# A change to a kernel

A Trainium2 kernel in raw Bass. Each change is traced through the code before it is run; then its result is given, and at the end why.

## The inputs

From the reference program:

~~~python
D_MODEL = 1024
BATCH = 1
SEQ = 512
DEPTH = 1
GRID_W = 64
CTX_LEN = 256
MIX_WIDTH = D_MODEL
HG_WIDTH = MIX_WIDTH // 2
HG_HEADS = 4
HG_KDIM = 128
HG_KEYS = HG_HEADS * HG_KDIM
HG_VDIM = HG_WIDTH // HG_HEADS
SC_WIDTH = MIX_WIDTH - HG_WIDTH
CONV_W = 3
CHUNK = 32
N_EXPERTS = 16
EC_CAPACITY = 2
EXPERT_DFF = 2 * D_MODEL
N_MOD = 6
EPS = 1e-6
IN_COLS = 3 * HG_KEYS + 2 * HG_WIDTH + 3 * SC_WIDTH
PLE_DIM = 256
NSA_HEADS = 8
NSA_GROUPS = 2
NSA_HPG = NSA_HEADS // NSA_GROUPS
HEAD_DIM = 64
CMP_LEN = 32
CMP_STRIDE = 16
CMP_HIDDEN = 256
SEL_LEN = 64
SEL_TOP = 16
WINDOW = 512
Q_BLOCK = 128
FORCE_SCORE = 1e4
CONV_CH = 512
CONV_WIDTH = 31
D_FF = 2816
FFN_CONV_WIDTH = 3
NEG = -1e30
NSA_Q = NSA_HEADS * HEAD_DIM
NSA_KV = 3 * 2 * NSA_GROUPS * HEAD_DIM
NSA_GATE = 3 * NSA_HEADS
CONV_IN = 2 * CONV_CH
MERGE = 2 * D_MODEL
N_IN = NSA_Q + NSA_KV + NSA_GATE + CONV_IN + MERGE
_drawn_inputs = setup_inputs
def setup_inputs(seed=0):
    out = dict(first_inputs(seed))
    for name, value in second_inputs(seed + 1).items():
        if name != "x":
            out[name + "_2"] = value
    return out
def setup_inputs(seed=0):
    import zlib
    import numpy as np
    out = dict(_drawn_inputs(seed))
    spreads = {}
    factors = {'ctx': 7.592,
     'c_ctx': 8.0,
     'norm_mix': 4.583,
     'norm_ffn': 7.118,
     'hg_norm': 8.0,
     'g_mix_2': 2.791,
     'cmp_pos_k_2': 24.063,
     'cmp_pos_v_2': 22.939,
     'conv_b_2': 4.027,
     'conv_ln_g_2': 2.899,
     'conv_ln_b_2': 8.0,
     'b_conv_out_2': 4.956,
     'ffn_conv_b_2': 4.112,
     'g_ple_2': 27.463}
    for name, (base, spread) in spreads.items():
        noise = np.random.default_rng([zlib.crc32(name.encode()), seed]).standard_normal(out[name].shape)
        drawn = base * np.exp(spread * noise) if base else spread * noise
        out[name] = jnp.asarray(drawn.astype(out[name].dtype))
    for name, factor in factors.items():
        out[name] = (out[name] * factor).astype(out[name].dtype)
    return out
~~~

## The kernel

This version passes the check below. Parts that the changes do not touch are left out, as marked.

~~~python
from contextlib import ExitStack
import concourse.bass as bass
from concourse import mybir
F32 = mybir.dt.float32
F32R = mybir.dt.float32r
I32 = mybir.dt.int32
ALU = mybir.AluOpType
ACT = mybir.ActivationFunctionType
AX = mybir.AxisListType
P = 128
T = 512
D = 1024
SLOT = 4096
EPS = 1e-6
NEG = -1e30
DMA_SEMS = (*(f"g{i}" for i in range(6)), *(f"cg{i}" for i in range(4)), *(f"zf{i}" for i in range(4)), "x0", "x1", "rows0", "rows", "small", "ctx", "wple", *(f"scale{i}" for i in range(4)), *(f"shift{i}" for i in range(4)), "w0", "w1", "ptok", "gf", "out",
            *(f"m{i}" for i in range(9)), "mx", "my", "mg0", "mg1", "mh0", "mh1", "mq0", "mq1")
SEMS = (
    "hi", "lo_v", "pe_gla",
    "pe_pre", "pe_ada", "pe_proj", "pe_scores", "pe_scan", "pe_inter", "pe_fill", "pe_mix", "pe_route", "pe_gather",
    "pe_half", "pe_up", "pe_down", "pe_comb", "pe_sq", "pe_z", "pe_cmp", "pe_att", "pe_val", "pe_mrg", "pe_ffn", "pe_ple", "pe_fin",
    "consts", "stage0", "cp0", "acc", "a_pre", "v_pre", "adatmp", "adaR", "adaT", "uh", "hx", "ul_v",
    "a_proj", "v_proj", "a_gla", "v_gla", "state", "a_fill", "v_fill", "g_y",
    "a_mix", "v_mix", "xt", "sq", "sqs", "wsq", "a_route", "v_route", "pe_back", "xt_back", "v_gather", "a_up", "v_up", "hT", "ys",
    "a_fin1", "v_fin1", "v_norm", "u2h", "u2l_v", "a_z", "v_z", "taps", "a_cmp", "v_cmp", "a_att", "v_att", "g_att",
    "turned_a", "turned_v", "oh", "ol", "a_mrg", "v_mrg", "a_ffn", "v_ffn", "gh", "gl_v",
    "a_ple", "v_ple", "a_fin", "v_fin",
)
class Dry:
    def __getattr__(self, name):
        return self
    def __call__(self, *a, **k):
        return self
def build_program(nc, I, out):
    ctx = ExitStack()
    with ctx:
        s = {n: ctx.enter_context(nc.semaphore("s_" + n)) for n in DMA_SEMS + SEMS}
        at, bank_of, count = {}, {}, {}
        def up(ins, name, *key):
            ins.then_inc(s[name], 1)
            count[name] = at[(name, *key)] = at[name] = count.get(name, 0) + 1
        def so_far(name):
            return count.get(name, 0)
        def val(name, *key):
            return at.get((name, *key) if key else name, 1) if counting else at[(name, *key) if key else name]
# ... lines 46 to 98 left out
        small = mem(600)
# ... lines 100 to 178 left out
        lb, oml, noml = small[:, 0:8], small[:, 8:16], small[:, 16:24]
        lbm, lb0, lb1 = small[:, 24:32], small[:, 32:40], small[:, 40:48]
        top = small[0:16, 144:208]
        msrc, mT, mperm = small[:, 272:288], small[0:16, 288:416], small[:, 540:556]
        U2H, U2L = v3(memR(4096, M), 8), v3(memR(4096, M + 4096), 8)
        r1, rr = mem(512, M + 12416), mem(512, M + 19584)
        gain12, rtok, brow = small[:, 560:568], small[:, 568:572], small[:, 576:592]
        roott, rootd = small[:, 595:599], v3(resets, 4)
# ... lines 187 to 204 left out
        KC = v3(small[:, 208:272], 2)
        VC = v3(small[:, 400:528], 2)
        st = [small[:, 24 * i:24 * i + 24] for i in range(4)]
        mx, sm = small[:, 96:128], small[:, 144:176]
        rt, nrt = small[:, 572:576], small[:, 536:540]
# ... lines 210 to 215 left out
        V2H, V2L = v3(memR(4096, M + 8192), 8), v3(memR(4096, M + 13440), 8)
# ... lines 217 to 223 left out
        gh = [(memR(512, M + 21504 + 1024 * i), memR(512, M + 22016 + 1024 * i)) for i in range(4)]
        sq4 = sq3
        E = v3(own(4096, M + 28288), 4)
        sum4 = mem(512, M + 20480)
        Y = v3(mem(4096, M + 4096), 4)
        gfin = mem(1024, M + 21504)
# ... lines 230 to 236 stand in the diff
            fill_at[tile] += n
            assert fill_at[tile] <= 128
            (rows1 if tile else rows0).append((stage[r0:r0 + n, tile, :], src))
            col[name] = PT[:, tile, r0:r0 + n]
        R = "(r c) -> r c"
        lrows("c", I["c"][0].rearrange(R, c=P), 8, 0)
# ... lines 243 to 262 left out
        def cols(w, c0, n):
            def parts(slot):
                dst = slot[:, 0:8 * n].rearrange("p (k n) -> p k n", k=8)
                return [(dst, w[:, c0:c0 + n].rearrange("(k p) n -> p k n", p=P))]
# ... lines 267 to 272 left out
        def rows(w, r0, nk):
            def parts(slot):
                dst = slot[:, 0:nk * D].rearrange("p (k n) -> p k n", k=nk)
# ... lines 276 to 306 left out
        ZF, VI, ZB, QC, GC, GATEC, VC_, GATEB, WO = range(9)
# ... lines 308 to 320 left out
        PG = len(chunks)
# ... lines 322 to 372 left out
        def sync(sp):
            def load_chunk(c, pieces=None):
                for i, (dst, src) in enumerate(chunks[c][0](whole(c))):
                    if pieces and i not in pieces:
                        continue
                    sp.dma_start(dst, src).then_inc(s[{ZF: f"zf{i}", CG: f"cg{i}"}.get(c, f"w{pair[c]}")], 16)
# ... lines 379 to 385 left out
            for q in range(4):
                load_chunk(ZF, [q])
                sp.dma_start(early[q][:, SCALE], ada_part(SCALE, q)).then_inc(s[f"scale{q}"], 16)
# ... lines 389 to 397 left out
            ):
                sp.dma_start(dst, src).then_inc(s["small"], 16)
# ... lines 400 to 421 left out
            sp.wait_ge(s["v_gla"], val("v_gla", "gates", 1))
# ... lines 423 to 436 left out
            for n in (0, 1, 2, 15, *range(3, 15), *range(16, NBLK)):
                if n == 1:
                    sp.wait_ge(s["pe_inter"], val("pe_inter", 1, 3))
                    sp.wait_ge(s["a_fill"], val("a_fill"))
                    sp.wait_ge(s["v_fill"], val("v_fill"))
                    sp.wait_ge(s["g_y"], val("g_y"))
                r, src = n % 24, block(n)
                k = (r - 16) // 2
                if n == 15:
# ... lines 446 to 448 left out
                    continue
                if n == 7:
                    sp.dma_start(once_y, src[:, 0:3072]).then_inc(s["my"], 16)
                    sp.dma_start(once_z, src[:, 3072:4096]).then_inc(s["my"], 16)
                    continue
                if n in HALVED:
                    for half, z in enumerate((slice(0, 2048), slice(2048, 4096))):
                        for m in HALVES.get(n, ()):
# ... lines 457 to 459 left out
                    continue
# ... lines 461 to 475 left out
                if n < NBLK - 4:
                    sp.dma_start(moe_slot[i], src).then_inc(s[f"m{i}"], 16)
                    continue
                sp.dma_start(moe_slot[i][:, 0:2048], src[:, 0:2048]).then_inc(s[f"m{i}"], 16)
                if r % 2:
                    for name, c0, c1 in (("mg", 2048, 4096),) if k == 2 else (("mh", 2048, 3072), ("mq", 3072, 4096)):
                        for e_ in range(2):
                            src = I["w_down"][0, 14 + e_][512 * k:512 * k + 512, :].rearrange("(p r) n -> p (r n)", p=P)
                            sp.dma_start(moe_slot[SLOT_OF[n - 1 + e_]][:, c0:c1], src[:, c0:c1]).then_inc(s[f"{name}{e_}"], 16)
            for c in range(N1, NC_):
                if c < N1 + 2:
                    sp.wait_ge(s["pe_down"], val("pe_down", 7, 1 + c - N1))
                elif c != CK1 + 1:
                    sp.wait_ge(s[freed(c - 2)[0]], val(*freed(c - 2)))
                if c == PG + 1:
                    sp.dma_start(gfin, I["g_final_2"].rearrange("(a d) -> a d", a=1).to_broadcast([P, D])).then_inc(s["gf"], 16)
                if c == GA1:
                    sp.wait_ge(s["pe_att"], val("pe_att", "pT", 7, 1, 2))
# ... lines 494 to 500 stand in the diff
        def half_used(n):
            assert n < 24
            return ("pe_half", n // 8, n % 8 // 2)
        def moe_used(n):
            if n == "ple":
                return ("pe_ple", "e", 7)
            p, r = divmod(n // 2, 12)
            return ("pe_down", p, r - 8) if r >= 8 else ("pe_up", p, r // 4, r % 4)
        def freed(c):
            fixed = {ZF: ("pe_proj", "cgate", 0, 1), VI: ("pe_proj", "vctx", 1), ZB: ("pe_proj", "sigb", 3),
# ... lines 511 to 517 left out
                     PG: ("pe_ple", "pg", 3, 0), PG + 1: ("pe_ple", "pg", 3, 1)}
# ... lines 519 to 524 left out
        def tensor(pe):
# ... lines 526 to 530 left out
            def take(key, *reader):
                b = turn["order"][turn["i"] % len(turn["order"])]
                turn["i"] += 1
                after(b)
                free[b], bank_of[key] = reader, b
                return banks[b]
            def claim(b, key, *reader):
                after(b)
                free[b], bank_of[key] = reader, b
                return banks[b]
            def hold(key, *reader):
                o = take(key, *reader)
                i_ = turn["i"] % len(turn["order"])
                turn["order"] = [x_ for x_ in turn["order"][i_:] + turn["order"][:i_] if x_ != bank_of[key]]
                turn["i"] = 0
                return o
            def let_go(key):
                i_ = turn["i"] % len(turn["order"])
                turn["order"] = turn["order"][i_:] + turn["order"][:i_] + [bank_of[key]]
# ... lines 550 to 556 left out
            def three(o, wh, wl, xh, xl, first, last):
                pe.matmul(o, wh, xh, start=first, stop=False)
                pe.matmul(o, wl, xh, start=False, stop=False)
                return pe.matmul(o, wh, xl, start=False, stop=last)
# ... lines 561 to 569 left out
            def tiles(c, nk):
                n = chunks[c][1] // nk
                return (z[:, 0:nk * n].rearrange("p (k n) -> p k n", k=nk) for z in (high_part(c), low_part(c)))
# ... lines 573 to 577 left out
            def project(o, c, j, xh, xl, nk=8, m=128, ks=None):
                wh, wl = tiles(c, nk)
# ... lines 580 to 584 left out
            def project_tokens(o, c, t, xh, xl):
                wh, wl = tiles(c, 8)
                z = slice(128 * t, 128 * t + 128)
                for k in range(8):
                    weights(c, k, 8)
                    ins = three(o[:, 0:512], xh[:, k, z], xl[:, k, z], wh[:, k, :], wl[:, k, :], k == 0, k == 7)
                return ins
# ... lines 592 to 595 left out
            def ada_columns(q, a, *bs):
                key = ("ada", q)
# ... lines 598 to 601 left out
                pe.wait_ge(s[f"scale{q}" if a == SCALE else f"shift{q}"], 16)
# ... lines 603 to 633 left out
            def ctx_gate(c, d):
                wh, wl = tiles(c, 8)
                for h2 in range(2):
                    o = take(("cg", d, h2), "a_proj", "cg", d, h2)
                    pe.wait_ge(s["v_proj"], val("v_proj", "hc"))
# ... lines 639 to 645 left out
            def ctx_turned(d):
                for t in range(2):
                    o = take(("ck", d, t), "v_proj", "ck", d, t)
                    pe.wait_ge(s["v_proj"], val("v_proj", "kc", d))
                    up(turn_blocks(o, [cA[:, h, 128 * t:128 * t + 128] for h in range(4)]), "pe_proj", "ck", d, t)
            def ctx_state(d):
                o = take(("s0", d), "v_proj", "s0", d)
                pe.wait_ge(s["v_proj"], val("v_proj", "ck", d, 1))
                pe.wait_ge(s["a_proj"], val("a_proj", "vctx", 1))
# ... lines 655 to 660 left out
            wh, wl = tiles(ZF, 8)
# ... lines 662 to 711 left out
            def ada_rows():
                pe.wait_ge(s["consts"], val("consts", "ones256"))
                pe.wait_ge(s["acc"], val("acc", 31))
                for b in range(2):
                    o = claim(b, ("adaR", b), "adaR", b)
                    part = acc[:, 2048 * b:2048 * b + 2048].rearrange("p (j g m) -> p g j m", j=4, g=4)
# ... lines 718 to 740 left out
            def gla(d):
                K = gK[d]
                pe.wait_ge(s["v_gla"], val("v_gla", "gates", d))
# ... lines 744 to 755 left out
                for t in range(4):
# ... lines 757 to 761 left out
                    pe.wait_ge(s["v_gla"], val("v_gla", "sc", d, t))
# ... lines 763 to 767 left out
                def scan_products(i):
                    os_ = [(n_, take(("kv", d, n_), "state", d, n_)) for n_ in (i, i + 1) if n_ < 15]
                    if i == 0:
                        pe.wait_ge(s["v_gla"], val("v_gla", "kt", d, 2))
                        pe.wait_ge(s["a_gla"], val("a_gla", "kt", d, 3))
# ... lines 773 to 779 left out
                def from_states(q):
                    pe.wait_ge(s["state"], val("state", d, 4 * q + 2))
                    if q == 0:
                        pe.wait_ge(s["v_proj"], val("v_proj", "s0", d))
# ... lines 784 to 806 left out
            def wout(c, os_, js, ks, first, last_, *ready_key):
                wh, wl = tiles(c, 8)
                for k in ks:
                    weights(c, k, 8)
                    if k >= 4:
                        pe.wait_ge(s["g_y"], val("g_y", k - 4))
# ... lines 813 to 839 left out
            pe.wait_ge(s["small"], 64)
# ... lines 841 to 848 left out
            def route_sums(d0):
                pe.wait_ge(s["v_route"], val("v_route", "wrm"))
                for d in (d0, d0 + 1):
                    g = 64 * (d % 2)
                    pe.wait_ge(s["sq"], val("sq", 1, d, 0))
# ... lines 854 to 918 left out
            def gather(p, k):
                i = p % 2
                o = take(("xs", p, k), "v_gather", "xs", p, k)[:, 0:128]
                pe.wait_ge(s["v_gather"], val("v_gather", "sp", p, *(() if p else ("first",))))
# ... lines 923 to 934 left out
            def combine(p, d):
# ... lines 936 to 938 left out
                else:
                    pe.wait_ge(s["ys"], val("ys", p, 1 if p < 7 else 0 if d else "first"))
# ... lines 941 to 988 left out
            def ple_product(n):
# ... lines 990 to 992 left out
                pe.wait_ge(s["a_ple"], val("a_ple", "pt", 1))
# ... lines 994 to 1070 left out
            def four(c, os_, gen, xh, xl, between=()):
                wh, wl = tiles(c, 8)
# ... lines 1073 to 1088 left out
            wh, wl = tiles(CG, 8)
            cols4 = [slice(128 * j, 128 * j + 128) for j in range(4)]
            for k in range(8):
                pe.wait_ge(s["hi"], val("hi", CG, k // 2 if k else "first"))
# ... lines 1093 to 1095 left out
                pe.wait_ge(s["lo_v"], val("lo_v", CG, k // 2 if k else "first"))
# ... lines 1097 to 1105 left out
            for j in range(4):
                if j == 1:
                    for name, row in (("rr", 0), ("r1", 32)):
                        o = take((name,), "a_fin1", name)
                        pe.wait_ge(s["a_fin1"], val("a_fin1", "root"))
# ... lines 1111 to 1119 left out
            def columns(c, c0, m, i):
                o = take(("ct", i), "a_z", "ct", i)
                wh, wl = tiles(c, 8)
# ... lines 1123 to 1277 left out
            for d in range(8):
                wh, wl = tiles(WO2, 4)
# ... lines 1280 to 1304 left out
            for d in range(8):
                wh, wl = tiles(CO2, 4)
# ... lines 1307 to 1309 left out
                for i in range(4):
                    weights(CO2, i, 4)
                    ins = three(o[:, :], wh[:, i, z], wl[:, i, z], CH[:, i, :], CL[:, i, :], i == 0, i == 3)
                up(ins, "pe_mrg", "yb", d)
            up(four(WO3, [take(("wo", d), "xt", "wo", d) for d in range(4)], 0, U2H, U2L), "pe_mrg", "wo", 3)
            for j in range(4):
                o = take(("wo", 4 + j), "xt", "wo", 4 + j)
                up(project(o[:, :], WO3 + 1, j, U2H, U2L), "pe_mrg", "wo", 4 + j)
            os_ = [take(("fg" if j < 2 else "fv", j % 2), "v_ffn", "sfg" if j < 2 else "sfv", j % 2) for j in range(4)]
            up(four(UP, os_, 3, V2H, V2L, ((square_sum, 3, "a_ffn", "ln"),)), "pe_ffn", "fv", 1)
            for c in range(1, 11):
                for j in range(2):
                    t = 2 * c + j
                    for n, part in enumerate(("fg", "fv")):
                        o = take((part, t), "v_ffn", "s" + part, t)
                        up(project(o[:, :], UP + c, 2 * n + j, V2H, V2L), "pe_ffn", part, t)
            def residual_turned(t, h):
                key, reader = ("ht", t, h), ("v_ple" if h else "a_ple", "ht", t, h)
                o = take(key, *reader) if h else claim(bank_of["dn", t], key, *reader)
                pe.wait_ge(s["xt"], val("xt", "dn", 4 * h + 3))
                up(turn_blocks(o, [XT[:, 4 * h + j, 128 * t:128 * t + 128] for j in range(4)]), "pe_ple", "ht", t, h)
            for h in range(2):
                os_ = [take(("dn", 4 * h + j), "xt", "dn", 4 * h + j) for j in range(4)]
                for i, (k0, nk) in enumerate(KD):
                    c = DN + 3 * h + i
                    wh, wl = tiles(c, nk)
                    for k in range(nk):
# ... lines 1337 to 1341 left out
                        zs = [slice(128 * j, 128 * j + 128) for j in range(4)]
                        ins = three_of_four([o[:, :] for o in os_], ([wh[:, k, z] for z in zs], [wl[:, k, z] for z in zs]),
# ... lines 1344 to 1347 left out
            wh, wl = tiles(PG, 8)
            gates = [take(("pg", t, 0), "a_ple", "pg", t, 0) for t in range(4)]
            for k in range(8):
                weights(PG, k, 8)
                u2_ready(4, k)
                for t in range(4):
                    z = slice(128 * t, 128 * t + 128)
                    ins = three(gates[t][:, :], V2H[:, k, z], V2L[:, k, z], wh[:, k, :], wl[:, k, :], k == 0, k == 7)
                    if k == 7:
                        up(ins, "pe_ple", "pg", t, 0)
                if k == 5:
                    o = take(("st", 4), "a_ple", "ln")
                    pe.wait_ge(s["sqs"], val("sqs", 4, 7))
                    for t in range(4):
                        ins = pe.matmul(o[:, 2 * t:2 * t + 2], sum4[:, 128 * t:128 * t + 128], onesD[:, 0:2], start=True, stop=True)
# ... lines 1363 to 1370 stand in the diff
            def copy(o, i):
                return a.activation(o, i, ACT.Copy)
            def ada_tmp(q):
                a.wait_ge(s["pe_ada"], val("pe_ada", q))
                if q > 1:
                    a.wait_ge(s["pe_ada"], val("pe_ada", "T", q - 2))
                up(copy(adatmp[q % 2], bank("ada", q)[:, :]), "adatmp", q)
            done = {g: [] for g in range(1, 6)}
            def square(g, d, ready_key, which=0, gain=1.0):
                bufs = (sq1, sq2, sq3, sq4)[g - 1]
                k = len(done[g])
                a.wait_ge(s["xt"], val("xt", *ready_key))
# ... lines 1383 to 1385 left out
                up(a.activation(bufs[k % 2], XT[:, d, :], ACT.Square, scale=gain), "sq", g, d, which)
                done[g].append((g, d, which))
            def inverse_root(o, g, name):
                a.wait_ge(s["pe_sq"], val("pe_sq", g, 7, 0))
                up(a.activation(o, bank("st", g)[:, :], ACT.Ln, bias=epst), name, "ln")
                a.wait_ge(s[name], val(name, "ln"))
                up(a.activation(o, o, ACT.Exp, scale=-0.5), name, "rstd")
            a.wait_ge(s["consts"], val("consts", "eps"))
            a.activation(small[:, 592:593], epst, ACT.Sqrt)
            for i in range(4):
                if i % 2 == 0:
                    a.wait_ge(s[f"x{i // 2}"], 16)
                up(a.activation(xn[:, i, :], xtok[:, i, :], ACT.Square, accum_out=ss[:, i:i + 1]), "a_pre", "sqx", i)
            a.wait_ge(s["a_pre"], val("a_pre", "sqx", 3))
            up(a.activation(ss[:, 0:4], ss[:, 0:4], ACT.Sqrt, bias=epst, scale=1.0 / D), "a_pre", "rs")
# ... lines 1401 to 1405 left out
            for t in range(4):
                a.wait_ge(s["pe_pre"], val("pe_pre", "xt", t, 0))
                up(copy(XT[:, 0:4, 128 * t:128 * t + 128], v3(bank("xt", t, 0)[:, :], 4)), "a_pre", "xt", t, 0)
# ... lines 1409 to 1412 left out
            def context_root():
                a.wait_ge(s["ctx"], 16)
                a.wait_ge(s["pe_pre"], val("pe_pre", "xt", 3, 1))
                for i in range(2):
                    if i:
                        a.wait_ge(s["a_pre"], val("a_pre", "sqc", 0))
                    up(a.activation(xn[:, 3, :], ctok[:, i, :], ACT.Square, accum_out=ss[:, 4 + i:5 + i]), "a_pre", "sqc", i)
                a.wait_ge(s["a_pre"], val("a_pre", "sqc", 1))
                up(a.activation(ss[:, 4:6], ss[:, 4:6], ACT.Sqrt, bias=epst, scale=1.0 / D), "a_pre", "rc")
# ... lines 1422 to 1435 left out
            def ctx_gate(d):
# ... lines 1437 to 1443 left out
                a.wait_ge(s["a_proj"], val("a_proj", "cg", d, 1))
# ... lines 1445 to 1447 left out
                a.wait_ge(s["v_proj"], val("v_proj", "last", d))
# ... lines 1449 to 1451 left out
            def gates(d):
                K = gK[d]
                a.wait_ge(s["v_proj"], val("v_proj", "s0", 1))
                a.wait_ge(s["a_proj"], val("a_proj", "sigb" if d else "sig", 3))
# ... lines 1456 to 1462 left out
                a.wait_ge(s["v_gla"], val("v_gla", "k", d))
                if d:
                    a.wait_ge(s["pe_scores"], val("pe_scores", 0, 3))
                    a.wait_ge(s["state"], val("state", 0, 14))
# ... lines 1467 to 1483 left out
            a.wait_ge(s["v_proj"], val("v_proj", "hcm"))
# ... lines 1485 to 1523 left out
            for j in range(2):
                a.wait_ge(s["v_fill"], val("v_fill", "u", j))
                up(a.activation(ymix[:, j, :], u[:, j, :], ACT.Copy, scale=col["conv_w"][:, 4 + j:5 + j]), "a_fill", "y0", j)
            tokens(1)
            for j in range(2, 4):
                a.wait_ge(s["v_fill"], val("v_fill", "u", j))
                up(a.activation(ymix[:, j, :], u[:, j, :], ACT.Copy, scale=col["conv_w"][:, 4 + j:5 + j]), "a_fill", "y0", j)
            for j in range(4):
                a.wait_ge(s["v_fill"], val("v_fill", "yb", j))
                if j < 3:
                    a.wait_ge(s["v_fill"], val("v_fill", "y2", j + 1))
# ... lines 1535 to 1564 left out
            for t in range(4):
                for half in range(2):
                    a.wait_ge(s["pe_route"], val("pe_route", "h2", t, half))
                    up(a.activation(H2[:, t, 512 * half:512 * half + 512], bank("h2", t, half)[:, :], ACT.Copy,
                                    scale=rtok[:, t:t + 1]), "a_route", "h2", t, half)
            def ple_kept(n):
                t, h = divmod(n, 2)
                a.wait_ge(s["pe_ple"], val("pe_ple", "e", n))
                up(copy(E[:, t, 512 * h:512 * h + 512], bank("e", n)[:, :]), "a_ple", "e", n)
            for p in range(8):
# ... lines 1575 to 1584 left out
                for fc in range(5):
# ... lines 1586 to 1592 left out
                    if p == 4 and 0 < fc < 3:
                        a.wait_ge(s["pe_ple"], val("pe_ple", "pt", fc - 1))
# ... lines 1595 to 1609 left out
            for d in range(8):
                a.wait_ge(s["xt"], val("xt", "moe", 7, d))
# ... lines 1612 to 1722 left out
            for d in range(8):
# ... lines 1724 to 1731 left out
                if d == 4:
# ... lines 1733 to 1737 left out
                    for j in range(4):
                        a.wait_ge(s["v_mrg"], val("v_mrg", "xn", j))
                        up(a.activation(CO[:, j, :], CO[:, j, :], ACT.Silu, scale=col["ln_g"][:, j:j + 1],
                                        bias=col["ln_b"][:, j:j + 1]), "a_mrg", "co", j)
# ... lines 1742 to 1749 left out
            def gained(gen, d, gain, name):
                a.wait_ge(s["xt"], val("xt", name, d))
# ... lines 1752 to 1759 left out
            def centre_tap(part, o, t, n):
                a.wait_ge(s["v_ffn"], val("v_ffn", "s" + part, t))
                if t > 1:
                    a.wait_ge(s["v_ffn"], val("v_ffn", "gf", t - 2))
                up(a.activation(o, scaled_up[part], ACT.Identity, scale=col["fcw2"][:, n:n + 1],
                                bias=col["fcb"][:, n:n + 1]), "a_ffn", part, t)
# ... lines 1766 to 1781 left out
            for n in range(44):
# ... lines 1783 to 1792 left out
                if h and kk in (7, 10, 13, 16):
                    t = kk // 3 - 2
                    a.wait_ge(s["gl_v"], val("gl_v", 30 + 2 * t))
                    a.wait_ge(s["pe_ple"], val("pe_ple", "ht", t, 0))
                    up(copy(Y[:, t, 0:512], bank("ht", t, 0)[:, :]), "a_ple", "ht", t, 0)
            for d in range(4, 8):
                gained(4, d, col["g_ple"], "dn")
            for d in range(4, 8):
                square(4, d, ("dn", d))
            a_divide(a, PG + 1)
            a.wait_ge(s["pe_sq"], val("pe_sq", 4, 7, 0))
            up(a.activation(rtok4, v3(bank("st", 4)[:, 0:8], 4)[:, :, 0], ACT.Ln, bias=epst), "a_ple", "ln")
# ... lines 1805 to 1825 stand in the diff
                up(a.activation(E[:, t, 0:512], E[:, t, 0:512], ACT.Copy, scale=rfin[:, t:t + 1]), "a_fin", "o", t)
            for t in range(4):
# ... lines 1828 to 1842 stand in the diff
            def own_wait(name):
                v.wait_ge(s[name], max(1, so_far(name)))
            up(v.memset(flat(stage), 0.0), "stage0")
            v.memset(eps12[0:32, :], EPS * EPS)
            v.memset(eps12[32:64, :], EPS)
            up(v.memset(flat(CP), 0.0), "cp0")
            v.wait_ge(s["pe_pre"], val("pe_pre", "pt"))
# ... lines 1850 to 1855 left out
            def add_squares(g, d):
                v.wait_ge(s["sq"], val("sq", g, d, 0))
# ... lines 1858 to 1864 left out
            def ada_bias(q):
                v.wait_ge(s["pe_ada"], val("pe_ada", "T", q))
                v.wait_ge(s["v_pre"], val("v_pre", "pt"))
                z = slice(2 * q, 2 * q + 2)
# ... lines 1869 to 1872 left out
            for t in range(4):
                v.wait_ge(s["pe_pre"], val("pe_pre", "xt", t, 1))
                up(v.tensor_copy(XT[:, 4:8, 128 * t:128 * t + 128], v3(bank("xt", t, 1)[:, :], 4)), "v_pre", "xt", t, 1)
            def modulation(q):
                z = slice(2 * q, 2 * q + 2)
# ... lines 1878 to 1904 left out
            for q in range(4):
                ada_bias(q)
                modulation(q)
                if q == 0:
                    v.wait_ge(s["a_pre"], val("a_pre", "xt", 3, 0))
# ... lines 1910 to 1926 left out
            def ctx_gate(d):
                v.wait_ge(s["a_proj"], val("a_proj", "cln", d, 3))
# ... lines 1929 to 1932 left out
                    up(v.tensor_scalar(cA[:, h, :], cA[:, h, :], n_, o_, ALU.mult, ALU.add), "v_proj", "ck1", d, h)
                own_wait("v_proj")
                up(v.tensor_copy(last, cB[:, :, 0 if d else 255]), "v_proj", "last", d)
                v.wait_ge(s["a_proj"], val("a_proj", "cexp", d, 3))
                up(v.tensor_tensor(cA, cA, cB, ALU.mult), "v_proj", "kc", d)
# ... lines 1938 to 1957 left out
            def gates(d):
                K = gK[d]
                v.wait_ge(s["a_gla"], val("a_gla", "ln", d, 3))
# ... lines 1961 to 1968 left out
                v.wait_ge(s["a_gla"], val("a_gla", "e", d))
                up(v.tensor_tensor(gE, gE, K, ALU.mult), "v_gla", "ek", d)
                v.wait_ge(s["a_gla"], val("a_gla", "d", d))
                v.wait_ge(s["a_proj"], val("a_proj", "q", 3))
                v.tensor_tensor(gD, gD, qT, ALU.mult)
                db = dec.rearrange("p h n -> p (h n)").unsqueeze(2).to_broadcast([P, 64, 32])
                v.wait_ge(s["v_gla"], val("v_gla", "ek", d))
# ... lines 1976 to 1982 left out
            v.wait_ge(s["a_proj"], val("a_proj", "cf", 1, 1))
# ... lines 1984 to 1986 left out
            v.wait_ge(s["a_proj"], val("a_proj", "hch"))
            up(v.tensor_tensor(HCL, CF, HCH.bitcast(F32), ALU.subtract), "v_proj", "hc")
# ... lines 1989 to 2007 left out
            v.wait_ge(s["small"], 64)
            def gate_gain(t):
                v.wait_ge(s["a_proj"], val("a_proj", "gtok", t))
                up(v.tensor_tensor(v3(gtok[:, t, :], 4), v3(gtok[:, t, :], 4), grow, ALU.mult), "v_proj", "gtok", t)
            cw = col["conv_w"]
            def gated(j):
                v.wait_ge(s["pe_fill"], val("pe_fill", "v", j))
                v.wait_ge(s["a_fill"], val("a_fill", "c", j))
                up(v.tensor_tensor(u[:, j, :], bank("cv", "v", j)[:, :], u[:, j, :], ALU.mult), "v_fill", "u", j)
            def convolved(j):
                y, x_ = (z.rearrange("p (r c) -> p r c", c=64) for z in (ymix[:, j, :], u[:, j, :]))
                v.wait_ge(s["v_fill"], val("v_fill", "u", j))
                v.wait_ge(s["a_fill"], val("a_fill", "y0", j))
                up(v.scalar_tensor_tensor(out=y[:, :, 1:64], in0=x_[:, :, 0:63], scalar=cw[:, j:j + 1], in1=y[:, :, 1:64],
                                          op0=ALU.mult, op1=ALU.add), "v_fill", "y1", j)
                v.wait_ge(s["v_fill"], val("v_fill", "y1", j))
                up(v.scalar_tensor_tensor(out=y[:, :, 0:63], in0=x_[:, :, 1:64], scalar=cw[:, 8 + j:9 + j], in1=y[:, :, 0:63],
                                          op0=ALU.mult, op1=ALU.add), "v_fill", "y2", j)
            def gla(d):
# ... lines 2027 to 2038 left out
                own_wait("v_gla")
# ... lines 2040 to 2046 left out
                for i in range(16):
                    n = 15 - i if d else i
                    if i < 15:
                        prev = Sring[:, (i - 1) % 7, :, :] if i else S0[:, d, :, :]
                        if i:
                            v.wait_ge(s["state"], val("state", d, i - 1))
# ... lines 2053 to 2066 left out
                    if d and i in (3, 7, 11, 15):
                        j = i // 4
                        v.wait_ge(s["pe_fill"], val("pe_fill", "b", j))
                        v.wait_ge(s["v_fill"], val("v_fill", "y2", j))
# ... lines 2071 to 2133 left out
            v.wait_ge(s["a_route"], val("a_route", "root"))
# ... lines 2135 to 2230 left out
                    up(v.tensor_tensor(o, bank("up", p, 1, fc).rearrange("a (p k) -> a p k", k=4),
                                       stm[:, fc, :].rearrange("a (p k) -> a p k", k=4), ALU.mult), "v_up", p, fc)
# ... lines 2233 to 2240 left out
            def first_rest(key, z):
                v.wait_ge(s["hi"], val("hi", CG, key))
                up(v.tensor_tensor(low_part(CG)[:, z], whole(CG)[:, z], high_part(CG)[:, z].bitcast(F32), ALU.subtract),
                   "lo_v", CG, key)
            def weighted_squares(d):
                v.wait_ge(s["sq"], val("sq", 2, d, 0))
# ... lines 2247 to 2255 left out
            def projected_rest(d):
                v.wait_ge(s["u2h"], val("u2h", 1, d))
                v.wait_ge(s["xt"], val("xt", "moe", 7, d))
# ... lines 2259 to 2330 left out
            def scaled(o, key, m=P):
                v.wait_ge(s["pe_z"], val("pe_z", *key))
# ... lines 2333 to 2362 left out
            def scored(un, n):
# ... lines 2364 to 2367 left out
                for g in range(2):
                    for t in ([0, 1], [2], [3])[n]:
                        N, c0, j = 128 * (t + 1), 128 * (t == 1), 4 * g + t
# ... lines 2371 to 2545 left out
            def token_scaled(part, t):
                v.wait_ge(s["pe_ffn"], val("pe_ffn", *(("fv", 1) if t < 2 else (part, t))))
                if t:
                    v.wait_ge(s["v_ffn"], val("v_ffn", part, t - 1))
                up(v.tensor_tensor(scaled_up[part], bank(part, t)[:, :], rstd3, ALU.mult), "v_ffn", "s" + part, t)
            def outer_taps(part, o, t, n):
                w0, w1_ = col["fcw01"][:, n:n + 1], col["fcw01"][:, 44 + n:45 + n]
                b = scaled_up[part]
                v.wait_ge(s["a_ffn"], val("a_ffn", part, t))
                up(v.scalar_tensor_tensor(out=o[:, 1:], in0=b[:, 0:T - 1], scalar=w1_, in1=o[:, 1:], op0=ALU.mult, op1=ALU.add),
                   "v_ffn", part, t, 1)
                own_wait("v_ffn")
                up(v.scalar_tensor_tensor(out=o[:, 2:], in0=b[:, 0:T - 2], scalar=w0, in1=o[:, 2:], op0=ALU.mult, op1=ALU.add),
                   "v_ffn", part, t)
# ... lines 2560 to 2578 left out
            for n in range(44):
# ... lines 2580 to 2588 left out
                        v_divide(v, DN + 3 * h + i + 1)
                if kk == 21:
                    v.wait_ge(s["pe_ffn"], val("pe_ffn", "dn", h, 21))
                    for d in range(4 * h, 4 * h + 4):
                        up(v.tensor_tensor(XT[:, d, :], bank("dn", d)[:, :], XT[:, d, :], ALU.add), "xt", "dn", d)
            for d in range(4, 8):
                gained(4, d, col["g_ple"])
# ... lines 2596 to 2620 stand in the diff
            def second_half(t):
                v.wait_ge(s["v_fin"], val("v_fin", "r", t))
                up(v.tensor_scalar(E[:, t, 512:1024], E[:, t, 512:1024], rfin[:, t:t + 1], None, ALU.mult), "v_fin", "o", t)
            def residual_kept(t):
                v.wait_ge(s["pe_ple"], val("pe_ple", "ht", t, 1))
                up(v.tensor_copy(Y[:, t, 512:1024], bank("ht", t, 1)[:, :]), "v_ple", "ht", t, 1)
            residual_kept(0)
            for t in range(4):
                added(t, 0)
            residual_kept(1)
            for t in range(4):
# ... lines 2632 to 2649 stand in the diff
            def select(o, op, fill, base, pattern, mult, *key):
                g.wait_ge(s["consts"], max(1, so_far("consts")))
                fresh(g.affine_select(out=o, in_=o, compare_op=op, fill=fill, base=base, pattern=pattern,
                                      channel_multiplier=mult), *key)
            fresh(g.memset(ident, 0.0), "id0")
            select(ident, ALU.not_equal, 1.0, 0, [[-1, 128]], 1, "ident")
            fresh(g.memset(epst, EPS), "eps")
# ... lines 2657 to 2659 left out
            fresh(g.memset(onesD, 1.0 / D), "onesD")
# ... lines 2661 to 2684 left out
            for j in range(4):
                g.wait_ge(s["a_fill"], val("a_fill", "yh", j))
                up(g.tensor_tensor(YL[:, j, :], ymix[:, j, :], YH[j].bitcast(F32), ALU.subtract), "g_y", j)
            def weights(un, g_):
                Pb, ri = scored_at(un), st[un % 4][:, 16:24]
                i, br = un // 2, un % 2
                g.wait_ge(s["v_att"], val("v_att", "ri", un, g_))
                if un == 0:
                    g.wait_ge(s["a_z"], val("a_z", "gt"))
                for t in range(4):
                    o = Pb[:, 1280 * g_ + off[t]:1280 * g_ + off[t] + 128 * (t + 1)]
                    j, gi = 4 * g_ + t, 8 * (1 + br) + 4 * g_ + i
                    up(g.tensor_scalar(o, o, ri[:, j:j + 1], GT[:, t, gi:gi + 1], ALU.mult, ALU.mult), "g_att", un, g_, t)
# ... lines 2698 to 2703 stand in the diff
            program(Dry())
        count.clear()
        counting = False
        block = ctx.enter_context(nc.Block())
        block.sync(sync)
        block.scalar(scalar)
# ... lines 2710 to 2732 left out
~~~

## The check

Each version is built for the chip and then run in the instruction-level simulator with its race detector on. The run must end, and the outputs must be finite and agree with the reference within bounds. A version can fail by a data race, a semaphore race, a deadlock, NaN or inf, wrong values, a read of memory that it has not written, or a refusal by the build. The simulator fills memory that was never written with NaN and refuses most reads of bytes that still belong to an earlier tile.

## Change 1, to the kernel above

~~~diff
--- before.py
+++ after.py
@@ -230,7 +230,7 @@
         gate = [mem(512, M + 22528 + 512 * i) for i in range(4)]
         spent = [mem(512, M + 24576 + 512 * i) for i in range(2)]
         rtok4, rfin, bfin = small[:, 100:104], small[:, 96:100], small[:, 104:108]
-        ssf = small[:, 108:116].rearrange("p (t h) -> p t h", h=2)
+        ssf, ssf_first = small[:, 108:116].rearrange("p (t h) -> p t h", h=2), small[:, 116:117]
         col, fill_at, rows0, rows1 = {}, [0] * 5, [], []
         def lrows(name, src, n, tile):
             r0 = fill_at[tile]
@@ -494,7 +494,10 @@
                 load_chunk(c)
             o_v = out[0].rearrange("(t p) d -> p t d", p=P)
             for t in range(4):
-                sp.wait_ge(s["a_fin"], val("a_fin", "o", t))
+                if t == 2:
+                    sp.wait_ge(s["g_y"], val("g_y", "o", 2))
+                else:
+                    sp.wait_ge(s["a_fin"], val("a_fin", "o", t))
                 sp.wait_ge(s["v_fin"], val("v_fin", "o", t))
                 sp.dma_start(o_v[:, t, :], E[:, t, :]).then_inc(s["out"], 16)
             sp.wait_ge(s["out"], 64)
@@ -1363,8 +1366,18 @@
                     up(ins, "pe_sq", 4, 7, 0)
             for t in range(4):
                 residual_turned(t, 1)
-                o = take(("pg", t, 1), "a_ple", "pg", t, 1)
-                up(project_tokens(o, PG + 1, t, V2H, V2L), "pe_ple", "pg", t, 1)
+                if t < 3:
+                    o = take(("pg", t, 1), "a_ple", "pg", t, 1)
+                    up(project_tokens(o, PG + 1, t, V2H, V2L), "pe_ple", "pg", t, 1)
+                    continue
+                wh, wl = tiles(PG + 1, 8)
+                for n0 in (0, 256):
+                    key = ("pg", 3, 1, *(() if n0 else ("first",)))
+                    o = take(key, "a_ple", *key)
+                    y = slice(n0, n0 + 256)
+                    for k in range(8):
+                        ins = three(o[:, y], V2H[:, k, 384:512], V2L[:, k, 384:512], wh[:, k, y], wl[:, k, y], k == 0, k == 7)
+                    up(ins, "pe_ple", *key)
         def scalar(a):
             def bank(*key):
                 return banks[bank_of[key]] if key in bank_of else banks[0]
@@ -1805,21 +1818,26 @@
             a.wait_ge(s["a_ple"], val("a_ple", "ln"))
             up(a.activation(rtok4, rtok4, ACT.Exp, scale=-0.5), "a_ple", "rstd")
             a.wait_ge(s["a_ple"], val("a_ple", "rstd"))
-            def gate_of(t, h):
-                a.wait_ge(s["pe_ple"], val("pe_ple", "pg", t, h))
+            def gate_of(t, h, *part):
+                z = {"first": slice(0, 256), "second": slice(256, 512)}[part[0]] if part else slice(0, 512)
+                a.wait_ge(s["pe_ple"], val("pe_ple", "pg", t, h, *(part if part == ("first",) else ())))
                 if h:
                     a.wait_ge(s["xt"], val("xt", "pg", t, 0))
-                up(a.activation(gate[t], bank("pg", t, h)[:, :], ACT.Sigmoid, scale=rtok4[:, t:t + 1]), "a_ple", "pg", t, h)
-            def squares(t, h):
-                a.wait_ge(s["xt"], val("xt", "pg", t, h))
+                up(a.activation(gate[t][:, z], bank("pg", t, h, *(part if part == ("first",) else ()))[:, z], ACT.Sigmoid, scale=rtok4[:, t:t + 1]),
+                   "a_ple", "pg", t, h, *(part if part == ("first",) else ()))
+            def squares(t, h, *part):
+                c0, c1, o = {(): (512 * h, 512 * h + 512, ssf[:, t, h:h + 1]), ("first",): (512, 768, ssf_first),
+                             ("second",): (768, 1024, ssf[:, t, h:h + 1])}[part]
+                key = ("pg", t, h, *(part if part == ("first",) else ()))
+                a.wait_ge(s["xt"], val("xt", *key))
                 if (t, h) != (0, 0):
                     a.wait_ge(s["a_fin"], so_far("a_fin"))
-                up(a.activation(spent[t % 2], Y[:, t, 512 * h:512 * h + 512], ACT.Square, accum_out=ssf[:, t, h:h + 1]),
-                   "a_fin", "sq", t, h)
+                up(a.activation(spent[t % 2][:, 0:c1 - c0], Y[:, t, c0:c1], ACT.Square, scale=1.0 / 32, accum_out=o),
+                   "a_fin", "sq", *key[1:])
             def root(t):
-                a.wait_ge(s["v_fin"], val("v_fin", "b", t))
+                a.wait_ge(s["v_fin"], val("v_fin", "b", t, *(("first",) if t == 3 else ())))
                 a.wait_ge(s["a_fin"], val("a_fin", "sq", t, 1))
-                up(a.activation(rfin[:, t:t + 1], ssf[:, t, 1:2], ACT.Sqrt, scale=1.0 / D, bias=bfin[:, t:t + 1]), "a_fin", "root", t)
+                up(a.activation(rfin[:, t:t + 1], ssf[:, t, 1:2], ACT.Sqrt, bias=bfin[:, t:t + 1]), "a_fin", "root", t)
             def first_half(t):
                 a.wait_ge(s["v_fin"], val("v_fin", "r", t))
                 a.wait_ge(s["v_fin"], val("v_fin", "g", t, 0))
@@ -1828,15 +1846,21 @@
                 gate_of(t, 0)
             for t in range(4):
                 squares(t, 0)
-            for t in range(4):
+            for t in range(3):
                 gate_of(t, 1)
-                if t == 3:
-                    root(2)
                 squares(t, 1)
-                for t_ in {1: (0, 1), 3: (3,)}.get(t, ()):
-                    root(t_)
-                for t_ in {1: (0, 1), 3: (2, 3)}.get(t, ()):
-                    first_half(t_)
+                if t == 1:
+                    root(0)
+                    root(1)
+                    first_half(0)
+                    first_half(1)
+            gate_of(3, 1, "first")
+            squares(3, 1, "first")
+            gate_of(3, 1, "second")
+            root(2)
+            squares(3, 1, "second")
+            root(3)
+            first_half(3)
         def vector(v):
             def bank(*key):
                 return banks[bank_of[key]] if key in bank_of else banks[0]
@@ -2596,25 +2620,28 @@
             for d in range(4, 8):
                 add_squares(4, d)
             v_divide(v, PG + 1)
-            def added(t, h):
-                z = slice(512 * h, 512 * h + 512)
-                v.wait_ge(s["a_ple"], val("a_ple", "pg", t, h))
+            def added(t, h, *part):
+                z = {(): slice(512 * h, 512 * h + 512), ("first",): slice(512, 768), ("second",): slice(768, 1024)}[part]
+                key = ("pg", t, h, *(part if part == ("first",) else ()))
+                v.wait_ge(s["a_ple"], val("a_ple", *key))
                 v.wait_ge(s["a_ple"], val("a_ple", "e", 2 * t + h))
-                up(v.tensor_tensor(gate[t], gate[t], E[:, t, z], ALU.mult), "v_ple", "g", t, h)
+                g_ = gate[t][:, z.start - 512 * h:z.stop - 512 * h]
+                up(v.tensor_tensor(g_, g_, E[:, t, z], ALU.mult), "v_ple", "g", *key[1:])
                 if h:
                     v.wait_ge(s["v_ple"], val("v_ple", "ht", t, 1))
                 else:
                     v.wait_ge(s["a_ple"], val("a_ple", "ht", t, 0))
                 own_wait("v_ple")
-                up(v.tensor_tensor(Y[:, t, z], Y[:, t, z], gate[t], ALU.add), "xt", "pg", t, h)
-            def final_gain(t, h):
-                z = slice(512 * h, 512 * h + 512)
+                up(v.tensor_tensor(Y[:, t, z], Y[:, t, z], g_, ALU.add), "xt", *key)
+            def final_gain(t, h, *part):
+                z = {(): slice(512 * h, 512 * h + 512), ("first",): slice(512, 768), ("second",): slice(768, 1024)}[part]
+                key = ("pg", t, h, *(part if part == ("first",) else ()))
                 v.wait_ge(s["gf"], 16)
-                v.wait_ge(s["xt"], val("xt", "pg", t, h))
-                up(v.tensor_tensor(E[:, t, z], Y[:, t, z], gfin[:, z], ALU.mult), "v_fin", "g", t, h)
+                v.wait_ge(s["xt"], val("xt", *key))
+                up(v.tensor_tensor(E[:, t, z], Y[:, t, z], gfin[:, z], ALU.mult), "v_fin", "g", *key[1:])
             def first_sum(t):
                 v.wait_ge(s["a_fin"], val("a_fin", "sq", t, 0))
-                up(v.tensor_scalar(bfin[:, t:t + 1], ssf[:, t, 0:1], 1.0 / D, EPS, ALU.mult, ALU.add), "v_fin", "b", t)
+                up(v.tensor_scalar(bfin[:, t:t + 1], ssf[:, t, 0:1], EPS, None, ALU.add), "v_fin", "b", t)
             def inverse(t):
                 v.wait_ge(s["a_fin"], val("a_fin", "root", t))
                 up(v.reciprocal(rfin[:, t:t + 1], rfin[:, t:t + 1]), "v_fin", "r", t)
@@ -2632,18 +2659,26 @@
                 final_gain(t, 0)
             for t in range(4):
                 first_sum(t)
-            for t in range(4):
+            for t in range(3):
                 if t > 1:
                     residual_kept(t)
                 added(t, 1)
-                if t == 3:
-                    inverse(2)
                 final_gain(t, 1)
-                for t_ in {1: (0, 1), 3: (3,)}.get(t, ()):
-                    if t == 3:
-                        second_half(2)
-                    inverse(t_)
-                    second_half(t_)
+                if t == 1:
+                    for t_ in range(2):
+                        inverse(t_)
+                        second_half(t_)
+            residual_kept(3)
+            added(3, 1, "first")
+            final_gain(3, 1, "first")
+            v.wait_ge(s["a_fin"], val("a_fin", "sq", 3, 1, "first"))
+            up(v.tensor_tensor(bfin[:, 3:4], bfin[:, 3:4], ssf_first, ALU.add), "v_fin", "b", 3, "first")
+            added(3, 1, "second")
+            inverse(2)
+            final_gain(3, 1, "second")
+            second_half(2)
+            inverse(3)
+            second_half(3)
         def gpsimd(g):
             def fresh(ins, *key):
                 up(ins, "consts", *key)
@@ -2698,6 +2733,9 @@
             for un in range(8):
                 weights(un, 0)
                 weights(un, 1)
+            g.wait_ge(s["v_fin"], val("v_fin", "r", 2))
+            g.wait_ge(s["v_fin"], val("v_fin", "g", 2, 0))
+            up(g.tensor_scalar(E[:, 2, 0:512], E[:, 2, 0:512], rfin[:, 2:3], None, ALU.mult), "g_y", "o", 2)
         FTS = {2: [mem(512, M + 20096), mem(512, M + 20608)]}
         counting = True
         for program in (tensor, scalar, vector, gpsimd):
~~~

### Trace

1. The hunks, in diff order.
   - Aliases: `ssf_first = small[:, 116:117]` is added.
   - `sync`: the store of token tile 2 waits on `g_y` key ("o", 2) instead of `a_fin`.
   - `tensor`: the last gate product (t = 3) is split into columns 0:256 and 256:512, in two taken banks with keys ("pg",3,1,"first") and ("pg",3,1).
   - `scalar`: `gate_of` and `squares` gain a part. Square uses `scale=1.0 / 32`, the root loses its scale, and `first_half(2)` is gone.
   - `vector`: `added` and `final_gain` gain a part. `first_sum` becomes ssf + EPS, and a new add puts `ssf_first` into `bfin[:, 3:4]`.
   - `vector` tail: t = 3 is unrolled.
   - `gpsimd`: a final `tensor_scalar` on `E[:, 2, 0:512]` increments `g_y` with key ("o", 2).

2. Aliases. `rfin` is 96:100, `rtok4` 100:104, `bfin` 104:108 and `ssf` 108:116, so column 116 is adjacent and not in that set. It lies inside `mx = small[:, 96:128]` of the attention phase, as its neighbours do. Its writer is the `accum_out=o` of squares(3,1,"first"). Its one reader waits on `val("a_fin", "sq", 3, 1, "first")`, the key which that instruction raises.

3. Split product on TensorE. For n0 = 0 the key is ("pg",3,1,"first") and `y` is 0:256. For n0 = 256 the key is ("pg",3,1) and `y` is 256:512. Each is one group in its own taken bank, with k == 0 starting and k == 7 stopping, so neither group's start clears the other's bits.
   - Does the omitted `weights(c, k, 8)` call leave a weight read unordered? The t = 0, 1 and 2 trips of `project_tokens` already issued it for PG + 1 on the same queue.
   - `freed(PG + 1)` names ("pe_ple","pg",3,1), which is the later half.

4. ScalarE reads of those banks. "first" reads `bank("pg",3,1,"first")[:, 0:256]`; "second" drops the part from the key and reads `bank("pg",3,1)[:, 256:512]`. Both match the columns written. The waits use the same keys, and the `take` readers are the matching `a_ple` keys.

5. Arithmetic. Squaring y/32 gives y²/1024, and D = 1024, so the accumulated sums are already parts of the mean. `bfin` = ssf0 + EPS and root = sqrt(ssf1 + bfin). For t = 3, `bfin` also takes `ssf_first`, and ssf[:,3,1] holds columns 768:1024. The values come out the same.

6. Is the VectorE read of `bfin[:, 3:4]`, written earlier by first_sum(3), ordered? The DRAIN does not make a same-engine read-after-write safe, so a wait is needed. `second_half(0)` waits on `val("v_fin", "r", 0)`, a count raised after all four "b" increments. That wait comes first on the queue and covers it. `root(3)` then waits on ("b",3,"first").

7. Tail order between ScalarE and VectorE.
   - ScalarE: gate first, squares first, gate second, root(2), squares second, root(3), first_half(3).
   - VectorE: added first, gain first, wait for sq first, add to `bfin`, added second, inverse(2), gain second, second_half(2), inverse(3), second_half(3).
   - Each wait points to something earlier on the other queue: squares second needs added second, which needs gate second, and inverse(2) needs root(2), which is issued without needing gain second. There is no cycle between these two.

8. The GpSimd instruction. `E` and `rfin` are SBUF, which the engine may access. It waits on `v_fin` ("r", 2) and ("g", 2, 0), so both operands are written by then. Its 512 columns do not overlap second_half(2)'s 512:1024. The local ordering stands.

9. Who else uses `g_y`? Printed increments are `"g_y", j` for j = 0..3, counts 1 to 4, and now the new one, count 5 if the omitted lines add none. The PE wait `val("g_y", k - 4)` is keyed and still means 1 to 4. `sync` has an unkeyed one, under `if n == 1`: `sp.wait_ge(s["g_y"], val("g_y"))`.

10. What does the unkeyed form return? `up` stores `at[(name, *key)] = at[name] = count...`, so `at["g_y"]` is the latest count. `val` without a key reads `at[name]`. The counting pass runs tensor, scalar, vector and gpsimd in full with `Dry`; then `count.clear()` runs, `counting = False` is set, and `block.sync(sync)` is the first real pass. `at` is not cleared there, so `sync` sees the final count of the counting pass. That was the YL count of 4 and is now 5, because the new `up(..., "g_y", "o", 2)` is the last line of `gpsimd`. Any unseen `g_y` increments would not alter this: the value is always the last one, and the new instruction raises it.

11. Follow that wait.
    - At n = 1, the second trip of the expert-weight loop, the sync queue stops until `g_y` reaches 5.
    - The fifth increment needs `g.wait_ge(s["v_fin"], val("v_fin", "g", 2, 0))`.
    - That is `final_gain(2, 0)`, which first does `v.wait_ge(s["gf"], 16)`.
    - `gf` is raised only by the `gfin` load at `c == PG + 1`, in the sync loop over `range(N1, NC_)`, which comes after the whole expert loop on the same queue.
    - So sync waits for GpSimd, GpSimd for VectorE, and VectorE for a DMA that sync has not issued. The expert weights for n = 1 onward are held back too.

12. Could another line release it? `gf` has one printed issue point, and `g_y` reaches its final count only from the last GpSimd line. The cycle closes on every schedule. The store wait `val("g_y", "o", 2)` is correct in itself, but lies far behind the block.

13. Weighing. The split product, the mean arithmetic, the `bfin` update and the tail order all hold. The reuse of `g_y` changes what the old unkeyed wait means, from the end of the YL split to the end of the kernel. The forecast is a deadlock at the n == 1 wait in `sync`, certain and met before any of the changed tail code runs.

Verdict before the run: it deadlocks (chance of passing: 3 in 100).

### Result

The version deadlocked.

~~~text
DeadlockException: Deadlock detected!
simulate(): machine quiescent with 27 timeline(s) still parked — deadlock:
  core 0 I-1062: parked on SemWait { wait: SyncWait { sync_type: semaphore, id: 165, ant_name: Some("s_pe_up"), wait_mode: sem_ge_imm, wait_value: Some(4), wait_reg: None }, receive_overhead_ns: 8 }
  core 0 I-184: parked on SemWait { wait: SyncWait { sync_type: semaphore, id: 196, ant_name: Some("s_g_y"), wait_mode: sem_ge_imm, wait_value: Some(5), wait_reg: None }, receive_overhead_ns: 0 }
  core 0 I-3041: parked on SemWait { wait: SyncWait { sync_type: semaphore, id: 163, ant_name: Some("s_pe_gather"), wait_mode: sem_ge_imm, wait_value: Some(3), wait_reg: None }, receive_overhead_ns: 7 }
[cut]
~~~

## Trying a fix

Steps 9 to 11 found it: I-184, parked on s_g_y at 5, is the unkeyed sync wait at n == 1; the pe_up and pe_gather waits starve behind it. The message is cut. A separate semaphore for the late product restores every unkeyed g_y wait, unseen ones included.

~~~diff
--- before.py
+++ after.py
@@ -25,5 +25,5 @@
     "a_fin1", "v_fin1", "v_norm", "u2h", "u2l_v", "a_z", "v_z", "taps", "a_cmp", "v_cmp", "a_att", "v_att", "g_att",
     "turned_a", "turned_v", "oh", "ol", "a_mrg", "v_mrg", "a_ffn", "v_ffn", "gh", "gl_v",
-    "a_ple", "v_ple", "a_fin", "v_fin",
+    "a_ple", "v_ple", "a_fin", "v_fin", "g_fin",
 )
 class Dry:
@@ -496,5 +496,5 @@
             for t in range(4):
                 if t == 2:
-                    sp.wait_ge(s["g_y"], val("g_y", "o", 2))
+                    sp.wait_ge(s["g_fin"], val("g_fin", "o", 2))
                 else:
                     sp.wait_ge(s["a_fin"], val("a_fin", "o", t))
@@ -2736,5 +2736,5 @@
             g.wait_ge(s["v_fin"], val("v_fin", "r", 2))
             g.wait_ge(s["v_fin"], val("v_fin", "g", 2, 0))
-            up(g.tensor_scalar(E[:, 2, 0:512], E[:, 2, 0:512], rfin[:, 2:3], None, ALU.mult), "g_y", "o", 2)
+            up(g.tensor_scalar(E[:, 2, 0:512], E[:, 2, 0:512], rfin[:, 2:3], None, ALU.mult), "g_fin", "o", 2)
         FTS = {2: [mem(512, M + 20096), mem(512, M + 20608)]}
         counting = True
~~~

With g_fin, the unkeyed wait again returns the count from before the change, so the expert loads and later gfin can proceed. The tile 2 store still waits for the GpSimd product. The new risk is one more semaphore: the printed lists held 139 and now hold 140, and the allocator may reserve some of the 256. A fault in the split tail could also have been hidden, but its waits and columns agree. Chance of passing: 90 in 100.

The patched version passed the check.

The pass confirms that moving the late increment to `g_fin` removes the deadlock and that 140 listed semaphores fit; the patched version was not run on a chip. It cures the fault, adds no order and gives up only one more semaphore. Keying the wait at `n == 1` was another place, not run. The cycle itself stands in the printed lines. That I-184 is the wait at `n == 1`, and that the waits on `pe_up` and `pe_gather` starve behind it, are likely readings: the message names no engine, and the waits on those two semaphores are in left-out lines.

## Why change 1 failed

The rule comes from the kernel's own code: called in `sync`, the first real pass, `val(name)` without a key returns the last count that the counting pass gave the semaphore. Before the change these lines were safe because the last printed `g_y` increment was that of the `YL` loop, which needs nothing that `sync` issues after the wait.

A chip would be harmed too: the wait is unsatisfiable in the program itself, which the Trainium skill's page on debugging hangs lists as a cause of kernel-level hangs (not run).

The trace in hindsight. The forecast was right. Steps 10 and 11 decided it, and both hold.

Step 9 rested on left-out lines with "count 5 if the omitted lines add none"; the message's wait value of 5 settles that. Step 12 relied on the one printed issue point of `gf`, and the deadlock agrees with it.

The failing run stopped before the tail, so it tests nothing in steps 2 to 8. The patched version keeps the split product, the `bfin` add and the GpSimd multiply, the last with only its semaphore changed, so the simulator accepts them together; no chip run shows them.

To carry over. When a change adds an increment to an existing semaphore, find every wait on that semaphore whose target is taken as the final count, and check whether the new increment depends on anything that the waiting queue issues later.
